# A change to a kernel

A Trainium2 kernel in raw Bass. Each change is traced through the code before it is run; then its result is given, and at the end why.

## The inputs

From the reference program:

~~~python
D_MODEL = 1024
BATCH = 1
SEQ = 256
DEPTH = 2
CHUNK = 64
CONV_CH = 512
CONV_WIDTH = 3
GLA_HEADS = 4
GLA_DK = 64
GLA_DV = 128
GLA_KW = GLA_HEADS * GLA_DK
GLA_VW = GLA_HEADS * GLA_DV
GATE_RANK = 16
GATE_NORMALIZER = 16.0
GATE_LOG_MIN = -1.0
MIX_WIDTH = CONV_CH + GLA_VW
IN_WIDTH = 3 * CONV_CH + 2 * GLA_KW + 2 * GLA_VW + GATE_RANK
IN_SPLITS = (
    CONV_CH,
    2 * CONV_CH,
    3 * CONV_CH,
    3 * CONV_CH + GLA_KW,
    3 * CONV_CH + 2 * GLA_KW,
    3 * CONV_CH + 2 * GLA_KW + GLA_VW,
    3 * CONV_CH + 2 * GLA_KW + 2 * GLA_VW,
)
D_FF = 2816
N_EXPERTS = 8
TOP_K = 2
D_FF_EXPERT = 2816
N_DENSE = (DEPTH + 1) // 2
N_MOE = DEPTH // 2
DEEPNORM_ALPHA = (2.0 * DEPTH) ** 0.25
DEEPNORM_BETA = (8.0 * DEPTH) ** -0.25
LN_EPS = 1e-5
RMS_EPS = 1e-6
N_A = DEPTH // 2
N_B = DEPTH - N_A
PLE_DIM = 256
FOX_HEADS = 16
FOX_HEAD_DIM = D_MODEL // FOX_HEADS
FOX_IN = 3 * D_MODEL + FOX_HEADS
FOX_GATE_BIAS = 3.0
MLA_HEADS = 16
QK_NOPE_DIM = 128
BLOCK_Q = 128
def setup_inputs(seed=0):
    out = dict(first_inputs(seed))
    for name, value in second_inputs(seed + 1).items():
        if name != "x":
            out[name + "_2"] = value
    return out
def setup_inputs(seed=0):
    import zlib
    import numpy as np
    out = dict(_drawn_inputs(seed))
    spreads = {}
    factors = {'gk_b': 8.0,
     'gla_norm_w': 5.828,
     'ple_b_gate_2': 8.0,
     'fox_b_f_2': 44.576,
     'mla_q_norm_2': 8.0,
     'kv_norm_2': 8.0}
    for name, (base, spread) in spreads.items():
        noise = np.random.default_rng([zlib.crc32(name.encode()), seed]).standard_normal(out[name].shape)
        drawn = base * np.exp(spread * noise) if base else spread * noise
        out[name] = __import__('jax').numpy.asarray(drawn.astype(out[name].dtype))
    for name, factor in factors.items():
        out[name] = (out[name] * factor).astype(out[name].dtype)
    return out
~~~

## The kernel

This version passes the check below. Parts that the changes do not touch are left out, as marked.

~~~python
from contextlib import ExitStack
from functools import partial
import numpy as np
import concourse.bass as bass
from concourse import mybir
F32 = mybir.dt.float32
F32R = mybir.dt.float32r
U32 = mybir.dt.uint32
ALU = mybir.AluOpType
ACT = mybir.ActivationFunctionType
AX = mybir.AxisListType
P = 128
S = 256
T = S // P
D = 1024
KD = D // P
# ... lines 17 to 34 left out
NU = FF // FU
# ... lines 36 to 49 left out
RW = 2
RD = 2
WSLOT = 4096
DSLOT = 2048
NEED_WIDE = 16
# ... lines 55 to 123 left out
    half = ROPE // 2
# ... lines 125 to 159 left out
        new.g, new.tg = self.g + e.get("g", 0), self.tg + e.get("tg", 0)
# ... lines 161 to 163 left out
        new.free, new.src = self.free + e.get("free", 0), self.src + e.get("src", 0)
        new.ln, new.lo = self.ln + e.get("ln", 0), self.lo + e.get("lo", 0)
        new.lin = self.lin + e.get("lin", 0)
        return new
def stages():
    plan = [("start", 0), ("ada", 0)]
    for l in range(DEPTH):
        plan += [("turned", l), ("modT", l), ("gla", l), ("trs8", "src"), ("out1", ("w_out", l)),
                 ("ln", ("mod", 2)), ("mod", 3), ("trs8", "src")]
        plan += [("ffn", "dense")] if l % 2 == 0 else [("router", 0), ("moe", 0)]
        plan += [("ln", ("mod", 5))]
        plan += [("adasum", l + 1)] if l + 1 < DEPTH else []
    for i in range(DEPTH):
        plan += [("trs8", "x")] + ([("kvdown", 0)] if i else []) + [("ffn", ("ffn1", i)), ("ln", ("half", 0))]
        plan += [("kvturn", 0), ("tr8", "x"), ("mla", 0), ("out2", ("mla", 0))] if i else \
                [("trs8", "x"), ("fox", 0), ("out1", ("fox", 0))]
# ... lines 180 to 186 stand in the diff
    tallies = [Tally()]
    for kind, _ in plan:
        tallies.append(tallies[-1].after(kind))
    steps = [(kind, arg, t, plan[max(i - 1, 0)][0]) for i, ((kind, arg), t) in enumerate(zip(plan, tallies))]
    def woven(i):
        kinds = [plan[j][0] if j < len(plan) else None for j in range(i, i + 4)]
        if kinds[0] == "ln" and kinds[1] == "trs8":
# ... lines 194 to 199 left out
    tied = {woven(i): i for i in range(len(plan)) if woven(i)}
# ... lines 201 to 204 left out
    def split_in_tail(i):
        return plan[i][0] == "ffn" and plan[i + 2][0] == "trs8" and plan[i + 3][0] in ("fox", "ple")
    def split_early(i):
        kind, _, n, _ = steps[i + 1 + (plan[i + 1][0] == "kvdown")]
        if kind in ("gla", "fox", "out1", "out2", "ple", "ffn"):
            return kind, n
        return None, None
    with ExitStack() as ctx:
        def sb(name, cols, dt=F32, rows=P):
            return ctx.enter_context(nc.sbuf_tensor(name, [rows, cols], dt))
        def sem(name):
            return ctx.enter_context(nc.semaphore(name))
        G = ctx.enter_context(nc.psum_tensor("G", [P, 2, 512], F32))
        TB = ctx.enter_context(nc.psum_tensor("TB", [P, 2, 512], F32))
        A = ctx.enter_context(nc.psum_tensor("A", [P, 4, 512], F32))
        wide = [sb(f"wide{i}", WSLOT) for i in range(RW)]
# ... lines 221 to 223 left out
        lnp = sb("ln_params", 2 * D)
# ... lines 225 to 238 left out
        BIG = 2 * 4096
        ARENA = BIG + 15360 + 768
        arena = sb("arena", ARENA)
        arena_at = nc.sbuf_base - 4 * ARENA
        def split_tensor(name, cols, at):
            return nc.alloc_sbuf_tensor_at(name, [P, cols], F32R, offset=at)
        uh = split_tensor("u_hi", KD * S, arena_at)
        ul = split_tensor("u_lo", KD * S, arena_at + 4 * 2048)
# ... lines 247 to 254 left out
        tail_hi = split_tensor("tail_hidden_hi", S, hbuf_at + 4 * T * FU)
        tail_lo = split_tensor("tail_hidden_lo", S, hbuf_at + 4 * (T * FU + S))
        piece_at = [arena_at + 4 * at for at in (*(BIG + 1024 * j for j in (6, 7, 8, 9, 10, 11, 12, 13, 2, 3, 4)), 6144)]
        w_hi = [split_tensor(f"w_hi{j}", 1024, piece_at[2 * j]) for j in range(6)]
        w_lo = [split_tensor(f"w_lo{j}", 1024, piece_at[2 * j + 1]) for j in range(6)]
        l_hi = [sb(f"l_hi{j}", 1024, F32R) for j in range(2)]
        l_lo = [sb(f"l_lo{j}", 1024, F32R) for j in range(2)]
# ... lines 262 to 264 left out
        kv_lo = [split_tensor("latent_w_lo0", 4 * KV_COLS, l_at + 4 * KD * KV_COLS),
                 split_tensor("latent_w_lo1", 4 * KV_COLS, arena_at + 4 * 6144)]
        gate_hi = split_tensor("gate_w_hi", 1024, arena_at + 4 * 4096)
        gate_lo = split_tensor("gate_w_lo", 1024, arena_at + 4 * 5120)
        def fox_tiles(p):
            return ([*zip(l_hi, l_lo)] + [(gate_hi, gate_lo), (o_hi[1], o_lo[1])])[p]
        def ple_tiles(p):
            return ([*zip(l_hi, l_lo)] + [(gate_hi, gate_lo), (w_hi[3], w_lo[3])]
# ... lines 273 to 278 stand in the diff
            if chunks == 2 and c == 0 and q >= 2:
                return w_hi[q], w_lo[q]
            return l_hi[q % 2], l_lo[q % 2]
        acc_cols = [nc.alloc_sbuf_tensor_at("ada_sums0", [P, ADA_COLS], F32, offset=l_at),
                    nc.alloc_sbuf_tensor_at("ada_sums1", [P, ADA_COLS], F32, offset=pack_at)]
        row_slot = [nc.alloc_sbuf_tensor_at("ada_row0", [P, ADA_COLS], F32, offset=l_at + 4 * ADA_COLS),
                    nc.alloc_sbuf_tensor_at("ada_row1", [P, ADA_COLS], F32, offset=arena_at + 4 * 4096)]
# ... lines 286 to 296 left out
        def area(at, *shape):
            size = 1
            for s in shape:
                size *= s
            v = arena[:, at:at + size]
            if len(shape) == 2:
                v = v.rearrange("p (a b) -> p a b", a=shape[0])
            if len(shape) == 3:
                v = v.rearrange("p (a b c) -> p a b c", a=shape[0], b=shape[1])
            return v
        uT = area(0, 16, S)
        src = area(4096, T, D)
# ... lines 309 to 316 left out
        gk = area(7680, T, KW)
        mod = area(BIG, 6, D)
        proj = area(BIG + 6144, T, 3088)
        convw = area(BIG + 12320, WIDTH, CONV)
        gnw = area(BIG + 13856, DV)
        glowT = area(BIG + 13984, S)
        gkw2 = area(BIG + 14240, KW)
        gkb = area(BIG + 14496, KW)
        low_raw = area(BIG + 14752, KD * RANK)
        low_hi = split_tensor("gla_low_hi", KD * RANK, arena_at + 4 * (BIG + 14880))
        low_lo = split_tensor("gla_low_lo", KD * RANK, arena_at + 4 * (BIG + 15008))
        cqT = area(2048, 3, S)
        ckvT = area(BIG + 15360, 2, S)
        krT = area(BIG + 15872, S)
        moe_sum = area(BIG, T, D)
# ... lines 332 to 394 left out
        g_done = sem("g_done")
        g_read = sem("g_read")
        t_done = sem("t_done")
        t_evac = sem("t_evac")
        acc_done = sem("acc_done")
        acc_free = sem("acc_free")
        down_used = sem("down_used")
        act_ready = sem("act_ready")
# ... lines 403 to 407 left out
        wide_full = [sem(f"wide_full{i}") for i in range(RW)]
        wide_full2 = [sem(f"wide_full2_{i}") for i in range(RW)]
# ... lines 410 to 450 left out
        gla_y = sem("gla_half_ready")
        gla_z = sem("conv_terms_ready")
        gla_conv = sem("conv_sums")
        gla_conv_read = sem("conv_sums_read")
# ... lines 455 to 469 left out
        norm_folded = sem("norm_and_modulation_folded")
# ... lines 471 to 477 left out
        hi_ready = sem("hi_ready")
        lo_ready = sem("lo_ready")
# ... lines 480 to 511 left out
        lin_used = sem("lin_used")
        cond_ready = sem("cond_ready")
        ada_used = sem("ada_used")
        ada_rows_ready = sem("ada_rows_ready")
# ... lines 516 to 585 left out
        def _(sp):
# ... lines 587 to 595 left out
            def fill(view_k, kt, cols, freed_by):
                w = state_w["w"]
                dst = wide[w % RW][:, 0:kt * cols].rearrange("p (k c) -> p k c", k=kt)
# ... lines 599 to 613 left out
            def fill_ada(l):
# ... lines 615 to 625 left out
                if l == 0:
                    sp.dma_start(con[:, :], I["con"]).then_inc(s_con, 16)
                for i in range(2, 4):
                    fill_mini(l, i, 0, GROUP_0_DOWN[i], i - 1)
            def mixer_half(l, c, half, n):
                w = state_w["w"]
                v = kview(I["w_in"][l])[:, :, GLA_CHUNKS[c] * 512:(GLA_CHUNKS[c] + 1) * 512] if c < 6 else \
# ... lines 633 to 639 stand in the diff
                    state_w["w"] = w + 1
            def load_up(slot, gate, up, at):
                gv = wide[slot][:, :].rearrange("p (k h f) -> p k h f", k=KD, h=2)
                sp.dma_start(gv[:, :, 0], kview(gate)[:, :, bass.ds(at, FU)]).then_inc(wide_full[slot], 16)
                sp.dma_start(gv[:, :, 1], kview(up)[:, :, bass.ds(at, FU)]).then_inc(wide_full2[slot], 16)
# ... lines 645 to 647 left out
            for index, (kind, arg, n, _) in enumerate(steps):
# ... lines 649 to 701 left out
                elif kind == "moe":
                    gates, ups, dns = I["moe_w_gate"][0], I["moe_w_up"][0], I["moe_w_down"][0]
                    sp.wait_ge(ada_used, ADA_ROWS * DEPTH)
                    def load_piece(p, at):
                        what, e, u, q = PIECES[at]
                        dst, full, j, ring = raw_piece(n, at)
# ... lines 708 to 758 left out
        def _(pe):
# ... lines 760 to 772 left out
            def tok(t):
                return slice(t * P, (t + 1) * P)
# ... lines 775 to 784 left out
            def transposes(tg, blocks):
                open_t(tg)
                for b, block_in in enumerate(blocks):
                    last = nc.tensor.transpose(TB[:, tg % 2, b * P:(b + 1) * P], block_in, ident)
                return last.then_inc(t_done, 1)
# ... lines 790 to 828 left out
            uhv = uh[:, :].rearrange("p (k s) -> p k s", k=KD)
            ulv = ul[:, :].rearrange("p (k s) -> p k s", k=KD)
            hthv = hth[:, :].rearrange("p (f s) -> p f s", f=2)
            htlv = htl[:, :].rearrange("p (f s) -> p f s", f=2)
            def mm3(o, a_hi, a_lo, b_hi, b_lo, start, stop):
                mm(o, a_hi, b_hi, start, False)
                mm(o, a_hi, b_lo, False, False)
                return mm(o, a_lo, b_hi, False, stop)
            def keep_clock(count, bank, cols=512):
                for _ in range(count):
                    mm(bank[:, 0:cols], ident, con[:, 0:cols], True, True)
# ... lines 840 to 873 left out
            def out_product(n, chunks, act_hi, act_lo, kpp, out_of, banks=0, first=False):
                def piece(c, q, tiles):
                    if banks and c == 0:
                        pe.wait_ge(acc_free, n.free - banks + max(banks // 2 + (banks == 4), (kpp * (q + 1) - 1) // 4 + 1))
                    hi, lo = (v[:, :].rearrange("p (k c) -> p k c", k=kpp) for v in out_tiles(chunks, c, q))
                    for kk in range(kpp):
                        k = kpp * q + kk
                        for t in tiles:
                            last = mm3(out_of(c, t), act_hi[:, k, tok(t)], act_lo[:, k, tok(t)], hi[:, kk, :], lo[:, kk, :],
                                       k == 0, k == 4 * kpp - 1)
                    return last
                if first:
                    pe.wait_ge(lo_ready, n.lo + 1)
                    piece(0, 0, range(T)).then_inc(lin_used, 1)
                    return
                for c in range(chunks - 1):
                    for q in range(2 if chunks == 2 else 4):
                        if banks and (c, q) == (0, 0):
                            continue
                        pe.wait_ge(lo_ready, n.lo + 4 * c + q + 1)
                        piece(c, q, range(T)).then_inc(lin_used, 1)
                for t in range(T):
                    if chunks == 2:
                        for q in (2, 3):
                            pe.wait_ge(lo_ready, n.lo + q + 1)
                            last = piece(0, q, (t,))
                            if t:
                                last.then_inc(lin_used, 1)
                    for q in range(4):
# ... lines 903 to 908 stand in the diff
                if kind == "out1":
                    out_product(n, 2, uhv, ulv, 2, lambda c, b: A[:, 2 * b + c, :], banks=2, first=first)
                else:
                    out_product(n, 4, yh[:, :].rearrange("p (k s) -> p k s", k=2 * KD),
                                yl[:, :].rearrange("p (k s) -> p k s", k=2 * KD), 4,
                                lambda c, b: A[:, 2 * b + c // 2, (c % 2) * 256:(c % 2 + 1) * 256], banks=4, first=first)
            def fox_head(n, turn):
                def values(t, which, q):
                    if t == 0:
                        pe.wait_ge(*((lo_ready, n.lo + q + 1) if which == "weight_low" else (hi_ready, n.lo + q + 1)))
                    if q % 2 == 0:
                        if which == "low":
                            pe.wait_ge(t_evac, n.tg - 3 + 2 * t + q // 2)
# ... lines 922 to 1347 left out
            def run_all(n, i):
# ... lines 1349 to 1358 left out
                def down_product(e, u):
# ... lines 1360 to 1362 left out
                    for q in range(unit_chunks(u)):
                        at = PIECE_AT["down", e, u, q]
                        pe.wait_ge(lo_ready, i * PAIR + (n.lo + at + 1))
                        for t in range(T):
                            for half in range(2):
                                cols = slice(half * 512, half * 512 + 512)
                                rows = slice(q * S + t * P, q * S + t * P + P)
# ... lines 1370 to 1431 left out
            for index, (kind, arg, n, before) in enumerate(steps):
# ... lines 1433 to 1461 left out
                elif kind == "tr8":
                    if plan[index + 1][0] == "mla":
                        pe.wait_ge(t_evac, n.tg)
                        kv_up(n, 0)
                    fill = CLOCK_FILL.get(index, (0, 0, 0))
                    pe.wait_ge(g_read, n.g)
                    for t in range(T):
                        keep_clock(fill[t], G[:, 1, :])
                        pe.wait_ge(src_ready, n.src - T + t + 1)
# ... lines 1471 to 1495 stand in the diff
                    if n.g:
                        pe.wait_ge(g_read, n.g - behind_ple)
                    if late_half(index):
                        ple = plan[index + 1]
# ... lines 1500 to 1515 left out
                elif kind == "gla":
# ... lines 1517 to 1597 left out
                    def between(c, q):
# ... lines 1599 to 1624 left out
                            heads_out(0)
                        if p == 16:
                            heads_out(1)
                        if p == 20:
# ... lines 1629 to 1645 stand in the diff
                    pe.wait_ge(t_evac, n.tg)
                    pe.wait_ge(dve_ready, n.dve)
                    pe.wait_ge(g_read, n.g)
                    full = pe.value_load(crowded[0:1, 0:1], min_val=0, max_val=1)
                    with pe.If(full == 0):
                        run_packed(n)
                    with pe.Else():
                        pe.wait_ge(acc_free, n.free)
# ... lines 1654 to 1656 left out
                elif kind == "router":
                    pe.wait_ge(t_evac, n.tg)
# ... lines 1659 to 1765 left out
        def _(act):
# ... lines 1767 to 1769 left out
            def link(ins):
                step[0] += 1
                ins.then_inc(act_step, 1)
                act.wait_ge(act_step, step[0])
# ... lines 1774 to 1823 left out
            def rounder(n, past, third_free, by_tile=False):
                def piece(j, c, q):
                    if q < 4:
                        w = n.w + j
                        act.wait_ge(wide_full[w % RW], ring_count((c - j) + past, w, RW, NEED_WIDE))
                        act.wait_ge(wide_full2[w % RW], ring_count((c - j) + past, w, RW, NEED_WIDE))
                        raw = wide[w % RW][:, q * 1024:(q + 1) * 1024]
                        if q < 3:
                            act.wait_ge(up_used, (c + past) * 3 + (3 * n.d - 2 + q)) if j or n.d else None
                        else:
                            third_free(j, c)
                        if j == 0 and q < 2 and n.d:
                            act.wait_ge(down_used, past + n.d)
                        to = w_hi[q]
                    else:
                        d = n.d + j
                        act.wait_ge(down_full[d % RD], ring_count((c - j) + past, d, RD, 16))
                        raw = down[d % RD][:, (q - 4) * 1024:(q - 3) * 1024]
                        if by_tile and j == NU - 1:
                            act.wait_ge(up_used, 3 * (n.d + j) + (q - 4) + 1)
                            to = w_hi[q - 4]
                        else:
                            if n.d or j:
                                act.wait_ge(down_used if q == 5 else down0_used, (c + past) + n.d)
                            to = w_hi[q]
                    nc.scalar.activation(to[:, :], raw, ACT.Copy).then_inc(hi_ready, 1)
# ... lines 1850 to 1955 left out
            def run_dense(n, tail, late):
                piece = dense_rounder(n)
# ... lines 1958 to 1963 left out
                def turned_tile(t):
# ... lines 1965 to 1967 left out
                    to = tail_hi[:, :].rearrange("p (f s) -> p f s", f=2) if t else \
# ... lines 1969 to 2022 left out
            def ple_piece(n, p):
                w = n.w + p // 4
                act.wait_ge((wide_full2 if p % 4 > 1 else wide_full)[w % RW], NEED_WIDE * (w // RW + 1))
# ... lines 2026 to 2029 left out
                nc.scalar.activation(ple_tiles(p)[0][:, :], wide[w % RW][:, p % 4 * 1024:(p % 4 + 1) * 1024], ACT.Copy) \
                    .then_inc(hi_ready, 1)
            def fox_piece(n, p):
# ... lines 2033 to 2038 stand in the diff
                kind, _, m, _ = steps[index + 3]
                if kind == "ple":
                    return partial(ple_piece, m)
                return partial(fox_piece, m)
            for index, (kind, arg, n, before) in enumerate(steps):
                if kind == "start":
                    act.wait_ge(c_turned, 1)
                    nc.scalar.activation(condT, TB[:, 0, 0:KD], ACT.Silu).then_inc(cond_ready, 1)
                elif kind in ("ada", "adasum"):
                    act.wait_ge(s_low, 16 * (arg + 1))
                    nc.scalar.activation(low_hi[:, :], low_raw, ACT.Copy).then_inc(gla_low_hi, 1)
                elif kind == "modT":
                    for i in range(4):
                        act.wait_ge(mod_done, KD * arg + 2 * i + 2)
                        nc.scalar.activation(uh[:, 2 * i * S:(2 * i + 2) * S], flat(area(4096, KD, S)[:, 2 * i:2 * i + 2, :]),
                                             ACT.Copy).then_inc(mod_high, 1)
                    linear(split_early(index)[1], range(2))
                elif kind == "trs8":
                    next_kind, m = split_early(index)
                    if next_kind == "ffn":
                        if plan[index - 2][0] not in ("moe", "ple"):
                            for q in range(4):
# ... lines 2061 to 2067 stand in the diff
                        nc.scalar.activation(flat(pT), G[:, 1, :], ACT.Copy).then_inc(ple_turned_read, 1)
                    groups = 2
                    dst = uh[:, :].rearrange("p (k s) -> p k s", k=4 * groups)
                    for i in range(T * groups):
                        t, j = turn_order(i, groups, before)
                        act.wait_ge(t_done, n.tg + i + 1)
# ... lines 2074 to 2084 stand in the diff
                        c, q = divmod(p, 4)
                        w = n.w + c
                        if q % 2 == 0:
                            act.wait_ge((wide_full2 if q else wide_full)[w % RW], NEED_WIDE * (w // RW + 1))
                        if chunks == 2:
                            if p >= 6:
                                act.wait_ge(lin_used, n.lin + p - 5)
                        elif c < chunks - 1:
                            act.wait_ge(lin_used, n.lin + p - 1)
                        elif q >= 2:
                            act.wait_ge(lin_used, n.lin + p - 3)
                        nc.scalar.activation(out_tiles(chunks, c, q)[0][:, :],
                                             wide[w % RW][:, q * 1024:(q + 1) * 1024], ACT.Copy).then_inc(hi_ready, 1)
# ... lines 2098 to 2106 left out
                elif kind == "gla":
# ... lines 2108 to 2126 left out
                    for p in range(2, 24):
# ... lines 2128 to 2136 left out
                        if p == 9:
                            for bank, dst in enumerate((gqT, gkT)):
                                act.wait_ge(gla_turned, 2 * arg + bank + 1)
                                nc.scalar.activation(flat(dst), A[:, bank, :], ACT.Copy).then_inc(gla_turns, 1)
                        if p == 17:
                            squares(0)
                        if p == 18:
                            squares(1)
                        if p == 21:
# ... lines 2146 to 2155 stand in the diff
                    act.wait_ge(dve_ready, n.dve)
                    full = act.value_load(crowded[0:1, 0:1], min_val=0, max_val=1)
                    next_piece = dense_rounder(steps[index + 3][2])
# ... lines 2159 to 2166 left out
                elif kind == "router":
                    act.wait_ge(src_ready, n.src)
# ... lines 2169 to 2237 left out
        def _(pool):
            def bc(row):
                return row.partition_broadcast(P)
            def load_ln(s):
                if s < 2 * DEPTH:
                    name = ("ln1", "ln2")[s % 2]
                    rows = I[f"{name}_g"][s // 2], I[f"{name}_b"][s // 2]
                elif s < 6 * DEPTH:
                    i, j = divmod(s - 2 * DEPTH, 4)
                    rows = I["ln_g_2"][i, j], I["ln_b_2"][i, j]
# ... lines 2248 to 2338 left out
        def _(dve):
            V = nc.vector
            step = [0]
            def link(ins):
                step[0] += 1
                ins.then_inc(dve_step, 1)
                dve.wait_ge(dve_step, step[0])
# ... lines 2346 to 2434 left out
            def resters(n, units, past, by_tile=False):
                def piece(j, c, q):
                    to = q
                    if q < 4:
                        raw = wide[(n.w + j) % RW][:, q * 1024:(q + 1) * 1024]
                        count = up_pieces(c, q)
                    else:
                        raw = down[(n.d + j) % RD][:, (q - 4) * 1024:(q - 3) * 1024]
                        count = down_pieces(c, q - 4, units)
                        if by_tile and j == units - 1:
                            to = q - 4
                    dve.wait_ge(hi_ready, past * 6 + count + n.lo)
                    V.tensor_tensor(w_lo[to][:, :], raw, w_hi[to][:, :].bitcast(F32), ALU.subtract).then_inc(lo_ready, 1)
# ... lines 2448 to 2475 left out
            def run_packed(n, next_rest, norm):
# ... lines 2477 to 2491 left out
                def add(p, e, t, bank):
# ... lines 2493 to 2620 left out
            def run_dense(n, tail, after_first, dense, late):
                piece = resters(n, NU, 0, True)
# ... lines 2623 to 2703 left out
            def fox_rest(n, p):
                hi, lo = fox_tiles(p)
                dve.wait_ge(hi_ready, n.lo + p + 1)
                V.tensor_tensor(lo[:, :], wide[n.w % RW][:, p * 1024:(p + 1) * 1024], hi[:, :].bitcast(F32), ALU.subtract) \
                    .then_inc(lo_ready, 1)
            def ple_rest(n, p):
                hi, lo = ple_tiles(p)
                dve.wait_ge(hi_ready, n.lo + p + 1)
                V.tensor_tensor(lo[:, :], wide[(n.w + p // 4) % RW][:, p % 4 * 1024:(p % 4 + 1) * 1024], hi[:, :].bitcast(F32),
                                ALU.subtract).then_inc(lo_ready, 1)
            def ple_gate(n, c, t):
                dve.wait_ge(g_done, n.g + 2 * c + t + 1)
                V.tensor_tensor(gt[:, t, c * 512:(c + 1) * 512], ple_bank(n, c, t), bgate[:, c * 512:(c + 1) * 512],
                                ALU.add).then_inc(g_read, 1)
            def lower_half(kind, n, i, groups, before=None):
                hi, lo = (v[:, :].rearrange("p (k s) -> p k s", k=4 * groups) for v in (uh, ul))
                t, j = turn_order(i, groups, before)
                at = (slice(None), slice(4 * j, 4 * j + 4), slice(t * P, (t + 1) * P))
                dve.wait_ge(act_ready, n.act + i + 1)
                V.tensor_tensor(lo[at], TB[:, (n.tg + i) % 2, :].rearrange("p (k s) -> p k s", k=4),
                                hi[at].bitcast(F32), ALU.subtract).then_inc(t_evac, 1)
            def modulate_turned(l):
                dve.wait_ge(ada_turned, l + 1)
                rows = G[:, 1, :].rearrange("p (b g r) -> p g b r", b=4, g=4)[:, :, :, 0]
                V.tensor_copy(mod_cols[:, 0:2], rows[:, 0:2])
                V.tensor_scalar(mod_cols[:, 2:4], rows[:, 2:4], 1.0, None, ALU.add).then_inc(ada_cols, 1)
# ... lines 2730 to 2732 left out
                def times_plus(k):
                    V.tensor_scalar(whole[:, k, :].rearrange("p (t s) -> p t s", t=T),
                                    A[:, k // 4:4:2, k % 4 * P:(k % 4 + 1) * P],
                                    mod_cols[:, 2 + k // 4, k % 4:k % 4 + 1], mod_cols[:, k // 4, k % 4:k % 4 + 1],
                                    ALU.mult, ALU.add).then_inc(mod_done, 1)
# ... lines 2738 to 2746 left out
                    if i:
                        rest(i - 1)
                rest(3)
            def fold(n):
                dve.wait_ge(s_ln, 32 * (n.ln + 1))
                dve.wait_ge(rows_in, 32 * (2 * (n.ln // 2) + 2))
                link(V.scalar_tensor_tensor(out=mod[:, 0, :], in0=mod[:, 4, :], scalar=1.0, in1=lnp[:, D:2 * D],
                                            op0=ALU.add, op1=ALU.mult))
                V.tensor_tensor(mod[:, 3, :], mod[:, 3, :], mod[:, 0, :], ALU.add).then_inc(norm_folded, 1)
                V.scalar_tensor_tensor(out=mod[:, 4, :], in0=mod[:, 4, :], scalar=1.0, in1=lnp[:, 0:D],
                                       op0=ALU.add, op1=ALU.mult).then_inc(norm_folded, 1)
            def folded(n, t, row):
                dve.wait_ge(norm_folded, 2 * (n.ln // 2 + 1))
                link(V.scalar_tensor_tensor(out=src[:, t, :], in0=x[:, t, :], scalar=mv[:, t, 0:1], in1=mod[:, row + 1, :],
                                            op0=ALU.subtract, op1=ALU.mult))
                dve.wait_ge(pool_ready, n.pool + t + 1)
                V.scalar_tensor_tensor(out=src[:, t, :], in0=src[:, t, :], scalar=rstd[:, t, 0:1], in1=mod[:, row, :],
                                       op0=ALU.mult, op1=ALU.add).then_inc(src_ready, 2)
# ... lines 2765 to 2796 left out
                V.tensor_scalar(ve[:, t, 0:1], mv[:, t, 1:2], (4.0 if arg[0] == "half" else 1.0) * LN_EPS, None,
                                ALU.add).then_inc(dve_ready, 1)
# ... lines 2799 to 2809 left out
                by_tile = before in ("out1", "out2")
# ... lines 2811 to 2872 left out
            for index, (kind, arg, n, before) in enumerate(steps):
# ... lines 2874 to 2887 left out
                elif kind == "gla":
# ... lines 2889 to 2947 left out
                    def between(c, q):
# ... lines 2949 to 2987 left out
                            normed(1)
                        if p == 22:
                            for t in range(T):
# ... lines 2991 to 2996 stand in the diff
                        if at == 2:
                            dve.wait_ge(g_read, n.g + 4 + b + 1)
                            zc = proj[:, b, C_C:C_C + CONV]
                            return V.tensor_tensor(zc, gla_bank(c, b), zc, ALU.mult)
                        if at == 5:
                            dve.wait_ge(gla_silu, T * arg + b + 1)
                            return V.tensor_copy(nmax[0:1, b:b + 1], dst[0:1, 0:1])
                        if at == 0:
                            dve.wait_ge(gla_conv_read, T * arg + b + 1)
                            return V.tensor_tensor(src[:, b, 0:CONV], gla_bank(c, b), dst, ALU.mult)
                        return V.tensor_copy(dst, gla_bank(c, b))
# ... lines 3008 to 3013 stand in the diff
                elif kind == "ln" and before == "moe":
                    pass
                elif kind == "ln" and woven(index):
                    woven_norm(index, arg, n, before)
                elif kind == "ln":
                    for t in range(T):
                        if before != "ffn":
                            dve.wait_ge(acc_done, n.acc - 1 + t)
                        residual(arg, n, before, t)
                        if t:
                            V.tensor_copy(nmax[0:1, 0:1], mv[0:1, 0, 0:1]).then_inc(acc_free, 1)
# ... lines 3025 to 3033 left out
                elif kind == "moe":
# ... lines 3035 to 3042 left out
                    with dve.Else():
# ... lines 3044 to 3047 left out
                            late_norm(1, part // 2, part % 2)
                        with dve.Fori(0, PAIRS) as i:
                            run_all(n, i)
# ... lines 3051 to 3057 stand in the diff
                        hi, lo = out_tiles(chunks, c, q)
                        dve.wait_ge(hi_ready, n.lo + p + 1)
                        V.tensor_tensor(lo[:, :], wide[(n.w + c) % RW][:, q * 1024:(q + 1) * 1024], hi[:, :].bitcast(F32),
# ... lines 3061 to 3067 stand in the diff
                                if before == "kvdown":
                                    early_rest(index, 1)
                            lower_half(kind, n, i, groups, before)
                        if before != "kvdown":
                            early_rest(index, 1)
                elif kind == "router":
# ... lines 3074 to 3080 left out
                    V.tensor_tensor(gap, top8[:, :, 1], top8[:, :, 0], ALU.subtract).then_inc(dve_ready, 1)
# ... lines 3082 to 3199 left out
~~~

## The check

Each version is built for the chip and then run in the instruction-level simulator with its race detector on. The run must end, and the outputs must be finite and agree with the reference within bounds. A version can fail by a data race, a semaphore race, a deadlock, NaN or inf, wrong values, a read of memory that it has not written, or a refusal by the build. The simulator fills memory that was never written with NaN and refuses most reads of bytes that still belong to an earlier tile.

## Change 1, to the kernel above

~~~diff
--- before.py
+++ after.py
@@ -180,7 +180,7 @@
         plan += [("ln", ("plain", 0)), ("trs8", "x"), ("ffn", ("ffn2", i)), ("ln", ("half", 0)),
                  ("trs8", "x"), ("ple", i), ("ln", ("gate", 0))]
     return plan
-CLOCK_FILL = {5: (3, 0, 2), 9: (0, 2, 0), 16: (3, 0, 2), 20: (2, 9, 0), 24: (3, 0, 0),
+CLOCK_FILL = {9: (0, 2, 0), 20: (2, 9, 0), 24: (3, 0, 0),
               27: (1, 1, 0), 31: (0, 0, 0), 34: (1, 0, 0), 37: (0, 1, 0), 46: (0, 0, 0), 49: (1, 0, 0)}
 def build(nc, I, out):
     plan = stages()
@@ -273,6 +273,12 @@
                     + [(w_hi[q], w_lo[q]) for q in range(4)])[p]
         o_hi = [split_tensor("out_hi0", 1024, arena_at + 4 * 6144), split_tensor("out_hi1", 1024, pack_at)]
         o_lo = [split_tensor("out_lo0", 1024, arena_at + 4 * 7168), split_tensor("out_lo1", 1024, pack_at + 4 * 1024)]
+        def mixer_out_tiles(c, q):
+            if c == 0 and q >= 2:
+                return w_hi[q], w_lo[q]
+            if c == 1 and q < 2:
+                return l_hi[q], l_lo[q]
+            return o_hi[q % 2], o_lo[q % 2]
         def out_tiles(chunks, c, q):
             if c == chunks - 1 and q < 2:
                 return o_hi[q], o_lo[q]
@@ -633,7 +639,8 @@
                     kview(I["w_out"][l])[:, :, (c - 6) * 512:(c - 5) * 512]
                 wait_slot(half)
                 rows = slice(4 * half, 4 * half + 4)
-                sp.dma_start(wide[w % RW][:, :].rearrange("p (k c) -> p k c", k=KD)[:, rows], v[:, rows]) \
+                from_rows = rows if c < 6 else slice(4 - 4 * half, 8 - 4 * half)
+                sp.dma_start(wide[w % RW][:, :].rearrange("p (k c) -> p k c", k=KD)[:, rows], v[:, from_rows]) \
                     .then_inc((wide_full, wide_full2)[half][w % RW], 16)
                 if half:
                     released.append((lo_ready, n.lo + 4 * c + 4))
@@ -903,6 +910,41 @@
                         if t == 0:
                             pe.wait_ge(lo_ready, n.lo + 4 * (chunks - 1) + q + 1)
                         last = piece(chunks - 1, q, (t,))
+                        if q == 3:
+                            last.then_inc(acc_done, 1)
+            def mixer_out(n, layer):
+                def piece(c, q, tiles):
+                    hi, lo = (v[:, :].rearrange("p (k c) -> p k c", k=2) for v in mixer_out_tiles(c, q))
+                    for kk in range(2):
+                        at = 2 * q + kk
+                        k = (at + 4) % KD
+                        for t in tiles:
+                            last = mm3(A[:, 2 * t + c, :], uhv[:, k, tok(t)], ulv[:, k, tok(t)], hi[:, kk, :], lo[:, kk, :],
+                                       at == 0, at == KD - 1)
+                    return last
+                pe.wait_ge(acc_free, n.free)
+                pe.wait_ge(gla_conv_read, T * (layer + 1))
+                pe.wait_ge(ada_rows_ready, 3 * layer + 2)
+                pe.wait_ge(t_evac, n.tg - T)
+                pe.wait_ge(lo_ready, n.lo + 1)
+                piece(0, 0, range(T)).then_inc(lin_used, 1)
+                for t in range(T):
+                    pe.wait_ge(g_read, n.g - 1 + t)
+                    transposes(n.tg - T + t, [src[:, t, tok(k)] for k in range(4)])
+                pe.wait_ge(lo_ready, n.lo + 2)
+                piece(0, 1, range(T)).then_inc(lin_used, 1)
+                pe.wait_ge(ada_rows_ready, 3 * layer + 3)
+                for t in range(T):
+                    pe.wait_ge(t_evac, n.tg - 1 + t)
+                    for q in (2, 3):
+                        pe.wait_ge(lo_ready, n.lo + q + 1)
+                        last = piece(0, q, (t,))
+                        if t:
+                            last.then_inc(lin_used, 1)
+                    for q in range(4):
+                        if t == 0:
+                            pe.wait_ge(lo_ready, n.lo + 4 + q + 1)
+                        last = piece(1, q, (t,))
                         if q == 3:
                             last.then_inc(acc_done, 1)
             def out_after(kind, n, first=False):
@@ -1471,25 +1513,14 @@
                         for j in range(2):
                             transposes(n.tg + 2 * t + j, [x[:, t, tok(4 * j + k)] for k in range(4)])
                 elif kind == "trs8":
-                    pe.wait_ge(t_evac, n.tg)
+                    if before != "gla":
+                        pe.wait_ge(t_evac, n.tg)
                     groups = 2
                     view = x if arg == "x" else src
                     first = n.src - (2 if before == "mod" and index in tied else 1)
                     second_half = None
                     fill = CLOCK_FILL.get(index, (0, 0, 0))
                     if before == "gla":
-                        layer = plan[index - 1][1]
-                        pe.wait_ge(g_read, n.g - 2)
-                        keep_clock(fill[0], TB[:, (n.tg + 1) % 2, :])
-                        for t in range(T):
-                            pe.wait_ge(gla_y, T * layer + t + 1)
-                            transposes(n.tg + t, [src[:, t, tok(4 + k)] for k in range(4)])
-                        for t in range(T):
-                            pe.wait_ge(g_read, n.g - 1 + t)
-                            transposes(n.tg + T + t, [src[:, t, tok(k)] for k in range(4)])
-                        pe.wait_ge(gla_conv_read, T * (layer + 1))
-                        pe.wait_ge(ada_rows_ready, 3 * layer + 3)
-                        keep_clock(fill[2], G[:, 1, :])
                         continue
                     spare = G[:, 1, :]
                     behind_ple = plan[index - 2][0] == "ple"
@@ -1629,17 +1660,21 @@
                             conv_sum(0)
                         if p == 21:
                             conv_sum(1)
+                        if p == 22:
+                            pe.wait_ge(g_read, n.g + 10)
+                            for t in range(T):
+                                pe.wait_ge(gla_y, T * arg + t + 1)
+                                transposes(n.tg + t, [src[:, t, tok(4 + k)] for k in range(4)])
                     if n.free:
                         pe.wait_ge(acc_free, n.free)
                     low_product()
                     linear(n, 6, uhv, ulv, 2, open_banks(n), gla_bank, g_done, True, between=between)
                 elif kind in ("out1", "out2"):
-                    pe.wait_ge(t_evac, n.tg)
                     if arg[0] != "w_out":
+                        pe.wait_ge(t_evac, n.tg)
                         out_after(kind, n)
                     else:
-                        pe.wait_ge(acc_free, n.free)
-                        out_product(n, 2, uhv, ulv, 2, lambda c, b: A[:, 2 * b + c, :])
+                        mixer_out(n, arg[1])
                 elif kind == "ffn":
                     run_dense(n, second_half, index == KV_AT + 1, late_order(index))
                 elif kind == "moe":
@@ -2033,6 +2068,18 @@
                 act.wait_ge((wide_full2 if p > 1 else wide_full)[n.w % RW], NEED_WIDE * (n.w // RW + 1))
                 nc.scalar.activation(fox_tiles(p)[0][:, :], wide[n.w % RW][:, p * 1024:(p + 1) * 1024], ACT.Copy) \
                     .then_inc(hi_ready, 1)
+            def mixer_out_piece(n, p):
+                c, q = divmod(p, 4)
+                w = n.w + c
+                act.wait_ge((wide_full2 if q > 1 else wide_full)[w % RW], NEED_WIDE * (w // RW + 1))
+                if p == 4:
+                    act.wait_ge(lin_used, n.lin)
+                if p == 5:
+                    act.wait_ge(g_done, n.g)
+                if p >= 6:
+                    act.wait_ge(lin_used, n.lin + p - 5)
+                nc.scalar.activation(mixer_out_tiles(c, q)[0][:, :], wide[w % RW][:, q * 1024:(q + 1) * 1024], ACT.Copy) \
+                    .then_inc(hi_ready, 1)
             def tail_piece(index):
                 if not split_in_tail(index):
                     return None
@@ -2061,7 +2108,7 @@
                                 if q == 2 and n.lin:
                                     act.wait_ge(lin_used, n.lin)
                                 dense_rounder(m)(0, 0, q)
-                    elif next_kind and not (index > 1 and split_in_tail(index - 2)):
+                    elif next_kind and before != "gla" and not (index > 1 and split_in_tail(index - 2)):
                         linear(m, range(2))
                     if next_kind == "ple":
                         act.wait_ge(ple_turned, plan[index + 1][1] + 1)
@@ -2074,11 +2121,17 @@
                         nc.scalar.activation(dst[:, 4 * j:4 * j + 4, t * P:(t + 1) * P],
                                              TB[:, (n.tg + i) % 2, :].rearrange("p (k s) -> p k s", k=4), ACT.Copy) \
                             .then_inc(act_ready, 1)
+                        if before == "gla" and i == 1:
+                            mixer_out_piece(m, 4)
+                            mixer_out_piece(m, 5)
                         if plan[index + 1][0] == "kvdown" and i == 1:
                             act.wait_ge(g_done, n.g)
                             for q in range(4):
                                 dense_rounder(m)(0, 0, q)
                             latent_squares(0)
+                elif kind == "out1" and arg[0] == "w_out":
+                    for p in (6, 7):
+                        mixer_out_piece(n, p)
                 elif kind in ("out1", "out2"):
                     chunks = 2 if kind == "out1" else 4
                     for p in range(2, 4 * chunks):
@@ -2146,10 +2199,15 @@
                             for t in range(T):
                                 act.wait_ge(g_done, n.g + 8 + t + 1)
                                 nc.scalar.activation(proj[:, t, C_G:C_G + VW], gla_bank(4, t), ACT.Silu).then_inc(gla_silu, 1)
-                    act.wait_ge(g_done, n.g + 12)
                     if arg == 0:
                         act.wait_ge(s_rout, 16)
                         nc.scalar.activation(rout_hi[:, :], routw[:, :], ACT.Copy).then_inc(rout_hi_ready, 1)
+                    out = steps[index + 2][2]
+                    mixer_out_piece(out, 0)
+                    mixer_out_piece(out, 1)
+                    act.wait_ge(gla_conv_read, T * (arg + 1))
+                    mixer_out_piece(out, 2)
+                    mixer_out_piece(out, 3)
                 elif kind == "ffn":
                     run_dense(n, tail_piece(index), late_order(index))
                 elif kind == "moe":
@@ -2991,6 +3049,18 @@
                                 y = src[:, t, CONV:CONV + VW]
                                 dve.wait_ge(gla_normed, T * arg + t + 1)
                                 V.tensor_tensor(y, y, proj[:, t, C_G:C_G + VW], ALU.mult).then_inc(gla_y, 1)
+                        if p == 24:
+                            for at in range(4):
+                                out_rest(at)
+                            for i in range(T):
+                                lower_half("trs8", steps[index + 1][2], i, 2, "gla")
+                    def out_rest(p):
+                        out = steps[index + 2][2]
+                        c, q = divmod(p, 4)
+                        hi, lo = mixer_out_tiles(c, q)
+                        dve.wait_ge(hi_ready, out.lo + p + 1)
+                        V.tensor_tensor(lo[:, :], wide[(out.w + c) % RW][:, q * 1024:(q + 1) * 1024], hi[:, :].bitcast(F32),
+                                        ALU.subtract).then_inc(lo_ready, 1)
                     def read_out(c, b):
                         at = GLA_CHUNKS[c]
                         dst = proj[:, b, at * 512:(at + 1) * 512]
@@ -3008,6 +3078,13 @@
                     linear(n, 6, read_out, between=between)
                     if arg == 0:
                         sum_rows(arg, 2, A[:, 3, :])
+                    for at in (4, 5):
+                        out_rest(at)
+                    for i in range(T, 2 * T):
+                        lower_half("trs8", steps[index + 1][2], i, 2, "gla")
+                    for at in (6, 7):
+                        out_rest(at)
+                    if arg == 0:
                         dve.wait_ge(rout_hi_ready, 1)
                         V.tensor_tensor(rout_lo[:, :], routw[:, :], rout_hi[:, :].bitcast(F32), ALU.subtract) \
                             .then_inc(rout_lo_ready, 1)
@@ -3051,7 +3128,7 @@
                         for q in range(4):
                             next_rest(0, 0, q)
                         norm(lambda t: None)
-                elif kind in ("out1", "out2"):
+                elif kind in ("out1", "out2") and arg[0] != "w_out":
                     chunks = 2 if kind == "out1" else 4
                     for p in range(2, 4 * chunks):
                         c, q = divmod(p, 4)
@@ -3061,7 +3138,7 @@
                                         ALU.subtract).then_inc(lo_ready, 1)
                 elif kind == "trs8":
                     groups = 2
-                    if index not in tied:
+                    if index not in tied and before != "gla":
                         for i in range(T * groups):
                             if i == (0 if before == "kvdown" else groups):
                                 early_rest(index, 0)
~~~

### Trace

1. The diff, in order.
 - `CLOCK_FILL` loses keys 5 and 16.
 - `mixer_out_tiles` is new: (0,0),(0,1) use `o_hi/o_lo`; (0,2),(0,3) use `w_hi/w_lo[2..3]`; (1,0),(1,1) use `l_hi/l_lo`; (1,2),(1,3) use `o_hi/o_lo`.
 - The `w_out` load swaps row halves through `from_rows`.
 - PE gains `mixer_out` (A banks, `lin_used`, TB transposes, `acc_done`). The `trs8` body after `gla` goes, and its first two transposes move into `gla` at `p == 22`.
 - ACT gains `mixer_out_piece`. It loses `act.wait_ge(g_done, n.g + 12)`, splits pieces 0 to 3 at the end of `gla`, 4 and 5 inside `trs8`, and 6 and 7 in `out1`.
 - DVE gains `out_rest`, and `lower_half` moves into `gla`: 0 and 1 at `p == 24`, 2 and 3 after `linear`. The old `out1` and `trs8` paths are excluded.

2. `CLOCK_FILL`: the lookup is `CLOCK_FILL.get(index, (0, 0, 0))`. A removed key yields zeros, and the removed `keep_clock` matmuls wrote scratch. This closes.

3. Do the swapped rows match the product? For half 0, `rows` is 0..3 and `from_rows` is `slice(4, 8)`; for half 1, `rows` is 4..7 and `from_rows` is `slice(0, 4)`. In `mixer_out`, q=0, kk=0 gives at=0, k=4; q=1, kk=1 gives at=3, k=7; q=2 gives k=0,1; q=3 gives k=2,3. Weight slot row `at` holds source row `(at + 4) % 8`, which matches. Start is at=0 and stop is at=7. A[:, 2t+c, :] gives banks 0, 2 for c=0 and 1, 3 for c=1, one group per bank. The arithmetic closes.

4. Semaphore counts for out. PE increments `lin_used` at (0,0), (0,1), and for t=1 at (0,2) and (0,3), four in all. ACT p=6 waits n.lin+1, which frees `o_hi[0]` after (0,0); p=7 waits n.lin+2, which frees `o_hi[1]`. DVE makes eight `lo_ready` increments: `out_rest` 0..3, 4, 5, 6, 7. PE waits n.lo+1 to n.lo+8. `acc_done` fires once per tile. `t_evac` gains four, from `lower_half` 0..3. All agree with the earlier totals.

5. Is there a cycle? PE at `p == 22` waits `g_read` n.g+10, then `gla_y`, which DVE makes at its p == 22. DVE at p == 24 waits for ACT pieces 0..3, then for `act_ready`. ACT pieces 0..3 wait for the weight load and `gla_conv_read`; ACT `trs8` i=0 waits for `t_done`, which PE supplies at `p == 22`. DVE then finishes `read_out` of chunk 5, `out_rest(4)` and `(5)`. PE issues the second pair of transposes after `lo_ready` n.lo+1 and `g_read` n.g-1+t, so i=2 and 3 follow. `out_rest(6)` waits for ACT p=6 and `lin_used` n.lin+1, from PE's first piece. No cycle shows in printed lines; the placement of `read_out(4)` in DVE's `linear` is left out.

6. Does moving the first transposes early let `uh` be overwritten too soon? The main input product is `linear(n, 6, uhv, ulv, 2, ...)`: its operands are `uh` and `ul` for all six chunks, 24 pieces at two k each. PE's `between` now issues the y transposes at p == 22, inside that call. If p counts pieces, chunk 5 is pieces 20 to 23 from zero, or 21 to 24 if p counts finished pieces. With the latter reading, two pieces remain, (5,2) and (5,3), reading k=4..7. With the former, at least (5,3) remains, reading k=6 and 7. The body of PE `linear` is left out, so the exact position is inferred from the numbering; DVE's use of p == 24 fits counting finished pieces.

7. Who writes `uh` after these transposes? ACT `trs8` has `act.wait_ge(t_done, n.tg + i + 1)` and then writes `dst[:, 4 * j:4 * j + 4, t * P:(t + 1) * P]` with `dst = uh`. The first two transposes take `src[:, t, tok(4 + k)]`, and `mixer_out` consumes k=4..7 first, so i=0 and 1 land on `uh` k=4..7. `t_done` n.tg+1 is posted by a transpose that stands before the remaining chunk 5 matmuls in PE order. PE completes matmuls in order, so it proves earlier matmuls done, not later ones.

8. Can another ACT wait close this? The old `act.wait_ge(g_done, n.g + 12)`, which did cover chunk 5, is deleted. Piece 0 waits `wide_full` for slot w, whose load is released by the rest of chunk 4. Pieces 2 and 3 add `gla_conv_read`; its waiters include DVE's `at == 0` read-out, so it comes before that read, and the conv sums are issued at p 20 and 21, before p 22. It says nothing of (5,3). Piece 4's `lin_used` n.lin and piece 5's `g_done` n.g stand after the i=1 copy, too late for i=0 and 1. Those two waits treat chunk 5 as possibly still running when the copies are already issued.

9. The low half. At p == 24 DVE runs `lower_half` 0 and 1, whose `dve.wait_ge(act_ready, ...)` follows the same ACT copies; it writes `ul` k=4..7, which `mm3(a_lo, b_hi)` of (5,2) and (5,3) reads. No printed wait on `g_done` n.g+12 precedes it. `ul` has the same unordered pair.

10. The overlay of pieces 2 and 3. `w_hi[3]` starts at BIG+12288. `proj` tile 1 starts at BIG+6144+3088 = BIG+9232, so this is its column 3056. If C_G is 2560, as the input split gives, columns 3056..3071 are still the gate, read by DVE at its p == 22 in `V.tensor_tensor(y, y, proj[...])`. ACT writes piece 3 after `gla_conv_read` only, with no wait on `gla_y`. Whoever increments `gla_conv_read` is left out, so this is possible but not settled. `w_lo[2]` is written by DVE after that read and behind its `hi_ready` wait for piece 2, which ACT posts after `gla_conv_read`.

11. TB and A. The first transposes now wait `g_read` n.g+10, the same number as the old `n.g - 2` after twelve. The second pair waits `t_evac` n.tg-T, so both slots have been read. A bank 3 is written only after `ada_rows_ready` 3*layer+3, and the conv sums are covered by `gla_conv_read`. Each closes on its wait.

12. Operands: ACT writes F32R in SBUF, and DVE subtracts SBUF inputs or one PSUM input. These are legal; the tiles only alias existing space.

13. Weighing: wiring, counts and arithmetic hold. The fault met first is the write of `uh` (ACT), and then of `ul` (DVE), while PE still has chunk 5 matmuls that read k=4..7, with only an earlier transpose's `t_done` between them. A second possible race is `w_hi[3]` over the gate columns. The remaining doubt is the hidden piece order in `linear`. The forecast is a data race.

Verdict before the run: it fails with a data race (chance of passing: 29 in 100).

### Result

The version failed with a data race.

~~~text
RaceCondition: Single-core race (core 0)
WRITE(u_hi_49) without proper synchronization with prior op READ(u_hi_49) which is PE instruction #484, but this WRITE is only synchronized with PE instructions through #478.
Prior Instruction I-2400 :  PE Matmult out=[dt.float32@G_set:[[1024, 128], [1, 512]]] in=[dt.float32r@l_lo1_set:[[1024, 128], [1, 512]], dt.float32r@u_hi_49_set+1536:[[2048, 128], [1, 128]]] start_tensor_calc=False stop_tensor_calc=False tile_size=(128, 128) tile_position=(0, 0) 
Current Instruction I-14903 : ACT Activation wait:S[t_done]>=1 out=[dt.float32r@u_hi_49_set+1024:[[2048, 128], [256, 4], [1, 128]]] in=[dt.float32@TB_set:[[1024, 128], [1, 512]], 0, 1, 0] func=ActivationFunctionType.Copy  update:S[act_ready]++1
~~~

## Trying a fix

Steps 6 to 8 found it: ACT I-14903, after `t_done` 1, writes `u_hi` +1024 (k=4..7, tile 0); PE #484, I-2400, reads +1536 (k=6) with `l_lo1`, only #478 being covered. The deleted `g_done` wait is the fault; restored before piece 3, it also covers step 10.

~~~diff
--- before.py
+++ after.py
@@ -2208,4 +2208,5 @@
                     act.wait_ge(gla_conv_read, T * (arg + 1))
                     mixer_out_piece(out, 2)
+                    act.wait_ge(g_done, n.g + 12)
                     mixer_out_piece(out, 3)
                 elif kind == "ffn":
~~~

Count n.g+12 ends chunk 5, so ACT's `uh` copies, and through `act_ready` DVE's `ul` writes, follow its last reads. PE passes `gla_y` before it, which covers `w_hi[3]` over the gate. A deadlock would need DVE's p == 24 to precede the split of piece 23; the in-order `lo_ready` counts make that unlikely. Pieces 0 to 2 stay early. Left-out users of `o_hi` and `pack_at` remain the main risk. Chance of passing: 69 in 100.

The patched version passed the check.

The run confirms that the restored wait removes the reported race and brings no deadlock; the patched version was not run on a chip. It cures the fault, and `ul` follows through `act_ready`. It gives up the overlap of the first two `uh` copies, and of piece 3, with the end of chunk 5. That piece 3 needed the wait is unproven. The deadlock argument about piece 23 guessed at the left-out `linear`.

## Why change 1 failed

The deciding rule is in the Trainium skill's page "TensorE: Matmul & The Clock Gate": matmuls start and complete in program order. A transpose's increment therefore vouches for what PE issued before it, and for nothing issued later. Before the change, those transposes stood after the product in PE order, and ACT's wait for the end of chunk 5 also came ahead of the `uh` copies of that `trs8`; so the fault took both the move and the deletion, not the deleted wait alone. A chip is exposed to the same overwrite.

The trace in hindsight. Steps 6 to 8 decided it, and they hold. Step 6 rested on the left-out body of `linear`; the message settles that reads of `uh` remained. After the covered transpose come four transposes for t = 1 and then two matmuls, which fits the distance from #478 to #484. So likely only (5,3) was left, and the (5,2) named in step 9 is probably too much. The `ul` pair of step 9 is not in the message.

Step 10's suspicion, `w_hi[3]` over gate columns 3056 to 3071 of `proj` tile 1, recounts correctly if C_G is 2560. The failing run stopped at another pair and did not report it. In the patched version PE passes its `gla_y` waits before the last increment of `g_done`, so piece 3 comes after the gate's reads whether or not a left-out line had already ordered it.

To carry over. When an instruction whose semaphore releases a write is moved ahead of other work of its engine, as these transposes were, check whether that write reaches tiles that the work issued after it still uses, and whether another wait covers that work; the moved instruction's own semaphore does not.
